# A change to a kernel

A Trainium2 kernel in Tile. Each change is traced through the code before it is run; then its result is given, and at the end why.

## The inputs

From the reference program:

~~~python
D_MODEL = 1024
BATCH = 1
SEQ = 2048
DEPTH = 1
N_MEM = 256
CONV_WIDTH = D_MODEL // 2
CONV_KERNEL = 31
RET_WIDTH = D_MODEL - CONV_WIDTH
RET_HEADS = 4
RET_HEAD_DIM = RET_WIDTH // RET_HEADS
RET_CHUNK = 128
ROPE_BASE = 10000.0
IN_COLS = 2 * CONV_WIDTH + 4 * RET_WIDTH
SPLITS = (CONV_WIDTH, 2 * CONV_WIDTH, 2 * CONV_WIDTH + RET_WIDTH,
          2 * CONV_WIDTH + 2 * RET_WIDTH, 2 * CONV_WIDTH + 3 * RET_WIDTH)
XATTN_HEADS = 4
XATTN_HEAD_DIM = D_MODEL // XATTN_HEADS
D_FF = 4 * D_MODEL
LN_EPS = 1e-5
DN_ALPHA = (2.0 * DEPTH) ** 0.25
DN_BETA = (8.0 * DEPTH) ** -0.25
kernel_name = "deepnorm_conformer_retention_hybrid"
_first_inputs = setup_inputs
_narrow_inputs = setup_inputs
~~~

The reference program's inputs, by name, type and shape:

~~~text
x: float32 [1, 2048, 1024]
mem: float32 [1, 256, 1024]
w_in: float32 [1, 1024, 3072]
conv_w: float32 [1, 31, 512]
conv_b: float32 [1, 512]
conv_ln_g: float32 [1, 512]
conv_ln_b: float32 [1, 512]
ret_gn_g: float32 [1, 512]
ret_gn_b: float32 [1, 512]
w_out: float32 [1, 1024, 1024]
ln1_g: float32 [1, 1024]
ln1_b: float32 [1, 1024]
w_xq: float32 [1, 1024, 1024]
w_xk: float32 [1, 1024, 1024]
w_xv: float32 [1, 1024, 1024]
w_xo: float32 [1, 1024, 1024]
ln2_g: float32 [1, 1024]
ln2_b: float32 [1, 1024]
w_up: float32 [1, 1024, 4096]
w_down: float32 [1, 4096, 1024]
ln3_g: float32 [1, 1024]
ln3_b: float32 [1, 1024]
~~~

## The kernel

This version passes the check below. Parts that the changes do not touch are left out, as marked.

~~~python
import math
from contextlib import ExitStack
import numpy as np
import concourse.bass as bass
import concourse.tile as tile
from concourse import mybir
from concourse.masks import make_identity
from concourse._compat import with_exitstack
F32 = mybir.dt.float32
F32R = mybir.dt.float32r
AF = mybir.ActivationFunctionType
ALU = mybir.AluOpType
PSUM = bass.MemoryType.PSUM
P = 128
D = 1024
S = 2048
KT = D // P
T = 1024
NH = S // T
CW = 512
TAPS = 31
HEADS = 4
HD = 128
NMEM = 256
XH = 4
DFF = 4096
FT = DFF // P
NBLK = FT // 4
EPS = 1e-5
ALPHA = 2.0 ** 0.25
BUFS = {"V": 3, "X": 16, "Ya": 10, "Yb": 6, "Z": 8, "R": 4, "B": 2, "Ha": 2, "Hb": 3, "Hc": 3}
@with_exitstack
def hybrid_layer(ctx: ExitStack, tc: tile.TileContext, a: dict, out: bass.AP):
# ... lines 34 to 36 left out
    def follow(ins, other):
        tc.add_manual_dep(ins.ins, other.ins.name,
                          mybir.DependencyInfo(mybir.DependencyClass.NoSync, mybir.DependencyReason.DATA),
                          reason="order as written")
    class Engine:
        def __init__(self, eng, kind):
            self.eng, self.kind, self.last = eng, kind, None
        def __getattr__(self, name):
            fn = getattr(self.eng, name)
            def op(*args, **kw):
                ins = fn(*args, **kw)
                if ordered[self.kind]:
                    if self.last is not None:
                        follow(ins, self.last)
                    self.last = ins
                return ins
            return op
    pe = Engine(nc.tensor, "pe")
    dve, act, pool = (Engine(e, "rest") for e in (nc.vector, nc.scalar, nc.gpsimd))
    scratch = ctx.enter_context(tc.tile_pool(name="scratch", bufs=1, space=bass.MemoryType.DRAM))
    cu_d = scratch.tile([4, P, S], F32, name="cu_d")
    rt_d = scratch.tile([4, P, S], F32, name="rt_d")
    x1_d = scratch.tile([S, D], F32, name="x1_d")
    x2_d = scratch.tile([S, D], F32, name="x2_d")
    xo_d = [scratch.tile([P, 7, 4, 512], F32, name=f"xo_d{h}") for h in range(NH)]
    h_d = [[scratch.tile([P, 2, 2, 2, 512], F32, name=f"h_d{h}_{b}") for b in range(NBLK)] for h in range(NH)]
    wuo_d = [[scratch.tile([P, 2, 512], F32, name=f"wuo_d{f}_{i}") for i in range(7)] for f in range(FT // 2)]
    wdo_d = [[scratch.tile([P, 2, 512], F32, name=f"wdo_d{f}_{i}") for i in range(7)] for f in range(FT // 2)]
    const = ctx.enter_context(tc.tile_pool(name="const", bufs=1))
    small = ctx.enter_context(tc.tile_pool(name="small", bufs=4))
    slots = ctx.enter_context(tc.tile_pool(name="slots", bufs=1))
    psum = ctx.enter_context(tc.tile_pool(name="psum", bufs=1, space=PSUM))
    def sb(tag, shape, name, dtype=F32):
        return slots.tile(shape, dtype, name=name, tag=tag, bufs=BUFS[tag])
    def pp(name, cols=512):
        return psum.tile([P, cols], F32, name=name, tag="p", bufs=3)
    def pt_(name):
        return psum.tile([P, 512], F32, name=name, tag="t", bufs=1)
    def psm(name, cols=512):
        return psum.tile([P, cols], F32, name=name, tag="s", bufs=2)
    def pw(name):
        return psum.tile([P, 512], F32, name=name, tag="w", bufs=2)
    last_load = [None]
    def load(dst, src):
        i = sp.dma_start(dst, src)
        if last_load[0] is not None:
            follow(i, last_load[0])
        last_load[0] = i
        return i
    ident = const.tile([P, P], F32, name="ident")
    make_identity(nc, ident)
    eps_t = const.tile([P, 1], F32, name="eps_t")
    pool.memset(eps_t, EPS)
    mhalf = const.tile([P, 4], F32, name="mhalf")
    pool.memset(mhalf, -0.5)
    def matmul(ps, lhsT, rhs, start, stop, **kw):
        pe.matmul(ps, lhsT=lhsT, rhs=rhs, start=start, stop=stop, **kw)
    def transpose(dst, src):
        pe.transpose(dst, src, ident)
    def passes(ps, lhi, llo, rhi, rlo, first, last, **kw):
        matmul(ps, lhi, rhi, first, False, **kw)
        matmul(ps, lhi, rlo, False, False, **kw)
        matmul(ps, llo, rhi, False, last, **kw)
    def run(units, hooks):
        hooks = sorted(hooks, key=lambda q: q[0])
        for i, unit in enumerate(units):
            while hooks and hooks[0][0] <= i:
                hooks.pop(0)[1]()
            unit()
        for _, fn in hooks:
            fn()
    def lo_pool(lo, raw, hi):
        shape = raw.shape
        if len(shape) == 2 and shape[1] > 512:
            for o in range(0, shape[1], 512):
                lo_pool(lo[:, o:o + 512], raw[:, o:o + 512], hi[:, o:o + 512])
        elif len(shape) == 3 and shape[1] * shape[2] > 512:
            for o in range(0, shape[1], shape[1] // 2):
                q = slice(o, o + shape[1] // 2)
                pool.tensor_tensor(lo[:, q, :], raw[:, q, :], hi[:, q, :].bitcast(F32), op=ALU.subtract)
        else:
            pool.tensor_tensor(lo, raw, hi.bitcast(F32), op=ALU.subtract)
    def lo_dve(lo, raw, hi):
        dve.tensor_tensor(lo, raw, hi.bitcast(F32), op=ALU.subtract)
    def half_stats(src, st, i):
        if st is None:
            st = small.tile([P, 2, 6], F32, name="st", tag="st")
        dve.bn_stats(st[:, i, :], src[:, i * 512:(i + 1) * 512])
        return st
    def mean_rstd(src, width, st=None):
        n = width // 512
        if st is None:
            for i in range(n):
                st = half_stats(src, st, i)
        mv = small.tile([P, 2], F32, name="mv", tag="mv")
        dve.bn_aggr(mv, st[:, :n, :])
        rs = small.tile([P, 1], F32, name="rs", tag="rs")
        pool.tensor_tensor(rs, mv[:, 1:2], eps_t, op=ALU.add)
        pool.tensor_tensor(rs, rs, mhalf[:, :1], op=ALU.pow)
        return mv, rs
    def norm(z, st=None):
        norm_late(z, st)()
    def norm_late(z, st=None):
        mv, rs = mean_rstd(z, D, st)
        nb = small.tile([P, 1], F32, name="nb", tag="nb")
        pool.tensor_scalar(nb, mv[:, 0:1], rs, -1.0, op0=ALU.mult, op1=ALU.mult)
        return lambda: act.activation(z, z, AF.Identity, scale=rs, bias=nb)
    def affine(z, g, b, dst, cut=512):
        for eng, sl in ((dve, slice(0, cut)), (pool, slice(cut, 1024)))[:1 if cut == D else 2]:
            eng.tensor_tensor(z[:, sl], z[:, sl], g[:, sl], op=ALU.mult)
            eng.tensor_tensor(z[:, sl], z[:, sl], b[:, sl], op=ALU.add)
        return sp.dma_start(dst, z)
    def layer_norm(z, g, b, dst):
        norm(z)
        return affine(z, g, b, dst)
    def layer_norm_last(z, g, b, dst, st):
        mv, rs = mean_rstd(z, D, st)
        nb = small.tile([P, 1], F32, name="nb", tag="nb")
        pool.tensor_scalar(nb, mv[:, 0:1], rs, -1.0, op0=ALU.mult, op1=ALU.mult)
        sl = slice(704, 1024)
        act.activation(z[:, sl], z[:, sl], AF.Identity, scale=rs, bias=nb)
        pool.tensor_tensor(z[:, sl], z[:, sl], g[:, sl], op=ALU.mult)
        pool.tensor_tensor(z[:, sl], z[:, sl], b[:, sl], op=ALU.add)
        for q in (slice(0, 352), slice(352, 704)):
            dve.scalar_tensor_tensor(z[:, q], z[:, q], mv[:, 0:1], g[:, q], op0=ALU.subtract, op1=ALU.mult)
            dve.scalar_tensor_tensor(z[:, q], z[:, q], rs, b[:, q], op0=ALU.mult, op1=ALU.add)
            sp.dma_start(dst[:, q], z[:, q])
        act.dma_start(dst[:, sl], z[:, sl])
    convw = const.tile([P, 4, TAPS], F32, name="convw")
    convb = const.tile([P, 4], F32, name="convb")
    halo = const.tile([P, 4, TAPS - 1], F32, name="halo")
    mask = const.tile([P, P], F32, name="mask")
    vsc = const.tile([P, HEADS], F32, name="vsc")
    epsn = const.tile([P, HEADS], F32, name="epsn")
    gng = const.tile([P, HEADS], F32, name="gng")
    gnb = const.tile([P, HEADS], F32, name="gnb")
    def load_consts():
        load(convw, a["conv_w"])
        load(convb, a["conv_b"])
        load(mask, a["mask"])
        load(vsc, a["vsc"])
        load(epsn, a["epsn"])
        load(gng, a["ret_gn_g"])
        load(gnb, a["ret_gn_b"])
        dve.tensor_scalar(convw, convw, 0.5, None, op0=ALU.mult)
        dve.tensor_scalar(gng, gng, 0.5, None, op0=ALU.mult)
        dve.tensor_scalar(gnb, gnb, 0.5, None, op0=ALU.mult)
    pending = []
    turn = [0]
    def pump(n):
        for _ in range(n):
            if not pending:
                return
            turn[0] += 1
            q = pending[turn[0] % min(2, len(pending))]
            q.pop(0)()
            if not q:
                pending.remove(q)
    def taps(n, units):
        return [((2 * i + 1) * units // (2 * n), lambda: pump(1)) for i in range(n)]
    def queue_conv(h, c, tb, u):
        state = {}
        o = tb * 512
        def first():
            state["acc"] = pw("cacc")
            dve.tensor_scalar(state["acc"], u[:, o:o + 512], convw[:, c, 0:1], convb[:, c:c + 1],
                              op0=ALU.mult, op1=ALU.add)
        def tap(k):
            dve.scalar_tensor_tensor(state["acc"], u[:, o + k:o + k + 512], convw[:, c, k:k + 1],
                                     state["acc"], op0=ALU.mult, op1=ALU.add)
        def last():
            tap(TAPS - 1)
            ev = sb("Z", [P, 512], "cev")
            act.copy(ev, state["acc"])
            t0 = h * T + o
            sp.dma_start(cu_d[c, :, t0:t0 + 512], ev)
# ... lines 213 to 215 left out
    def raw_ahead(upto):
        while fed[0] < min(upto, len(feed)):
            feed[fed[0]].append(feed[fed[0]][0]())
            fed[0] += 1
    def split_next():
        raw_ahead(fed[1] + 4)
        _, split, raw = feed[fed[1]]
        fed[1] += 1
        split(raw)
    def feed_x(h, tb, k):
        def go():
            raw = sb("R", [P, 2, 512], "xraw")
            t0 = h * T + tb * 512
            load(raw, a["xT"][:, k:k + 2, t0:t0 + 512])
            return raw
        def split(raw):
            hi = sb("X", [P, 2, 512], "xhi", F32R)
            lo = sb("X", [P, 2, 512], "xlo", F32R)
            act.copy(hi, raw)
            (lo_pool if h else lo_dve)(lo, raw, hi)
            xall.setdefault((h, tb), []).append((hi, lo))
        feed.append([go, split])
    def feed_w(i, k):
        def go():
            raw = sb("R", [P, 2, 384], "wraw")
            _, c, part = groups[i]
            load(raw, a["w_in"][c + 4 * part][:, k:k + 2, :])
            return raw
        def split(raw):
            hi = sb("Ya" if k < 6 else "Yb", [P, 2, 384], "whi", F32R)
            lo = sb("Ya" if k < 4 else "Yb", [P, 2, 384], "wlo", F32R)
            act.copy(hi, raw)
            lo_pool(lo, raw, hi)
            wq.setdefault(i, []).append((hi, lo))
        feed.append([go, split])
    def feed_out(k):
        def go():
            raw = sb("R", [P, D], "worw")
            load(raw, a["w_out"][k])
            return raw
        def split(raw):
            hi = sb("X", [P, D], "wohi", F32R)
            lo = sb("X", [P, D], "wolo", F32R)
            act.copy(hi, raw)
            (lo_dve if k < 4 and k % 2 else lo_pool)(lo, raw, hi)
            wout[k] = (hi, lo)
        feed.append([go, split])
# ... lines 263 to 265 left out
    def stages():
        cur = later[:]
        later.clear()
        return cur
    def head_tile(h, hd, tt, wg, sg, gn, extra):
# ... lines 271 to 276 left out
        def unit(k):
            xh, xl = xt[k // 2]
            wh, wl = wg[k // 2]
            passes(ps, xh[:, k % 2, tk], xl[:, k % 2, tk], wh[:, k % 2, :], wl[:, k % 2, :], k == 0, k == KT - 1)
# ... lines 281 to 283 left out
        def v4(t):
            return t.rearrange("p (g s d) -> p g s d", g=2, s=2)
        def tab(i):
            return aux[:, i, :].rearrange("p (s d) -> p s d", s=2).unsqueeze(1).broadcast_to([P, 2, 2, 64])
# ... lines 288 to 291 left out
        qkb = sb("Hb", [P, 512], "qkb")
# ... lines 293 to 297 left out
        if j == 0:
            gn["yr"] = sb("B", [P, 2, 512], "yr")
            gn["bst"] = small.tile([P, 4, 6], F32, name="bst", tag="bst")
            gn["mv"] = small.tile([P, 4, 2], F32, name="mv4", tag="mv4")
        yr, bst, mv4 = gn["yr"], gn["bst"], gn["mv"]
        ysb = yr[:, 0, :]
        def s1():
            pt = pt_("pt")
            transpose(pt[:, 0:P], qk[:, 0:P])
            transpose(pt[:, P:2 * P], qk[:, P:2 * P])
            act.copy(qkT, pt[:, 0:256])
            psW = psm("psW", P)
            matmul(psW, qk[:, P:2 * P], vt, True, True)
            if gi == 0:
                act.copy(new, psW)
            else:
                dve.scalar_tensor_tensor(new, old, cd[hd], psW, op0=ALU.mult, op1=ALU.add)
        def s2():
            psS = psm("psS", P)
            matmul(psS, qkT[:, P:2 * P], qkT[:, 0:P], True, True)
            dve.scalar_tensor_tensor(sT, psS, 1.0 / cd[hd], mask, op0=ALU.mult, op1=ALU.mult)
            later.append((2, s3))
        def s3():
# ... lines 321 to 329 left out
            rs4 = small.tile([P, 4], F32, name="rs4", tag="rs4")
# ... lines 331 to 334 left out
        def s4():
            rs4 = gn["rs"]
            for i in range(4):
                y = ysb[:, i * P:(i + 1) * P]
                dve.tensor_scalar(y, y, mv4[:, i, 0:1], rs4[:, i:i + 1], op0=ALU.subtract, op1=ALU.mult)
            later.append((6, s5))
        def s5():
            pyt = pt_("pyt")
            for i in range(4):
                transpose(pyt[:, i * P:(i + 1) * P], ysb[:, i * P:(i + 1) * P])
            r = yr[:, 1, :]
            act.activation(r, pyt, AF.Identity, scale=gng[:, hd:hd + 1], bias=gnb[:, hd:hd + 1])
            tb = tt // 4
            pool.tensor_tensor(r, r, sg[:, tb * 512:(tb + 1) * 512], op=ALU.mult)
            t0 = h * T + tb * 512
            sp.dma_start(rt_d[hd, :, t0:t0 + 512], r)
        later.append((4, s1))
        later.append((8, s2))
    NT = S // P
    wout = {}
    def bcast(tag, names, width):
        t = sb(tag, [P, len(names), width], "bc_" + names[0])
        for i, n in enumerate(names):
            load(t[:, i, :], a[n].partition_broadcast(P))
        return [t[:, i, :] for i in range(len(names))]
    order = [4, 5, 6, 7, 0, 1, 2, 3]
    blk = {}
    ready = {}
    clgb = []
    def load_b(tt):
        if tt % 2 == 0:
            t0 = tt * P
            for nm, src in (("c", cu_d), ("r", rt_d)):
                blk[nm, tt] = blk[nm, tt + 1] = sb("Ya", [P, 4, 256], nm + "blk")
                load(blk[nm, tt], src[:, :, t0:t0 + 256].rearrange("c p t -> p c t"))
        xr = sb("Z", [P, D], "xr")
        load(xr, a["x"][tt * P:(tt + 1) * P, :])
        ready[tt] = [xr]
    def prep_b(tt, bank):
        cblk = blk.pop(("c", tt))
        tk = slice((tt % 2) * P, (tt % 2 + 1) * P)
        pt = bank("bt")
        for c in range(4):
            transpose(pt[:, c * P:(c + 1) * P], cblk[:, c, tk])
        ready[tt] += [pt, *mean_rstd(pt, CW)]
    def prep_b1(tt):
        xr, pt, mv, rs = ready[tt]
        rblk = blk.pop(("r", tt))
        clg, clb = clgb
        tk = slice((tt % 2) * P, (tt % 2 + 1) * P)
        hhi = sb("Yb", [P, KT, P], "hhi", F32R)
        hlo = sb("Yb", [P, KT, P], "hlo", F32R)
        z = sb("Ha", [P, CW], "z")
        dve.scalar_tensor_tensor(z, pt, mv[:, 0:1], clg, op0=ALU.subtract, op1=ALU.mult)
        dve.scalar_tensor_tensor(z, z, rs, clb, op0=ALU.mult, op1=ALU.add)
        th = sb("Hb", [P, CW], "thb")
        act.activation(th, z, AF.Tanh, scale=0.5)
        act.copy(hhi[:, 4:8, :], rblk[:, :, tk])
        lo_pool(hlo[:, 4:8, :], rblk[:, :, tk], hhi[:, 4:8, :])
        def silu():
            dve.scalar_tensor_tensor(z, th, 1.0, z, op0=ALU.add, op1=ALU.mult)
        ready[tt] = [xr, hhi, hlo, z, silu]
    def prep_b2(tt):
        xr, hhi, hlo, z, _ = ready[tt]
        pb = psm("bt2")
        for c in range(4):
            transpose(pb[:, c * P:(c + 1) * P], z[:, c * P:(c + 1) * P])
        h2 = hhi[:, 0:4, :].rearrange("p c t -> p (c t)")
        l2 = hlo[:, 0:4, :].rearrange("p c t -> p (c t)")
        act.mul(h2, pb, 0.5)
        dve.scalar_tensor_tensor(l2, pb, 0.5, h2.bitcast(F32), op0=ALU.mult, op1=ALU.subtract)
    def out_b(tt, hooks):
        xr, hhi, hlo = ready.pop(tt)[:3]
        ps = [pp("po") for _ in range(2)]
        def unit(n, i):
            sl = slice(n * 512, (n + 1) * 512)
            k = order[i]
            whi, wlo = wout[k]
            passes(ps[n], hhi[:, k, :], hlo[:, k, :], whi[:, sl], wlo[:, sl], i == 0, i == KT - 1)
            if i == KT - 1:
                dve.scalar_tensor_tensor(xr[:, sl], xr[:, sl], ALPHA, ps[n], op0=ALU.mult, op1=ALU.add)
        if tt == 0:
            seq = [(n, i) for q in range(2) for n in range(2) for i in range(4 * q, 4 * q + 4)]
        else:
            seq = [(n, i) for n in range(2) for i in range(KT)]
        run([lambda q=q: unit(*q) for q in seq], hooks)
        layer_norm(xr, l1g, l1b, x1_d[tt * P:(tt + 1) * P, :])
    def load_cln():
        clgb.extend(bcast("Ya", ["conv_ln_g", "conv_ln_b"], CW))
        load_b(0)
    def tail_hooks(tt):
        hooks = {1: [(1, load_cln)], 5: [(1, lambda: prep_b(0, pp)), (7, lambda: prep_b1(0))],
                 6: [(3, lambda: ready[0][4]()), (5, lambda: load_b(1))], 7: [(1, lambda: prep_b2(0))]}
        return hooks.get(tt, [])
    mem = []
    def load_mem():
        for k in range(0, KT, 4):
            raw = sb("R", [P, 4, NMEM], "mraw")
            load(raw, a["memT"][:, k:k + 4, :])
            hi = sb("Ya", [P, 4, NMEM], "mhi", F32R)
            lo = sb("Ya", [P, 4, NMEM], "mlo", F32R)
            act.copy(hi, raw)
            lo_pool(lo, raw, hi)
            mem.append((hi, lo))
    def load_c(w, i, dve_lo, tag="Yb"):
        raw = sb("R", [P, D], "craw")
        load(raw, a[w][i])
        hi = sb(tag, [P, D], "chi", F32R)
        lo = sb(tag, [P, D], "clo", F32R)
        act.copy(hi, raw)
        (lo_dve if dve_lo else lo_pool)(lo, raw, hi)
        return hi, lo
    KP = range(0, KT, 2)
    groups = [(h, c, part) for h in range(NH) for c in range(4) for part in range(2)]
    wq = {}
    xall = {}
# ... lines 451 to 458 left out
    for k in order:
        feed_out(k)
    for _ in range(2 * len(KP)):
        split_next()
    load_consts()
    ordered["pe"] = ordered["rest"] = True
    for gi, (h, c, part) in enumerate(groups):
        wg = wq.pop(gi)
        if part == 0:
            u = sb("Z", [P, TAPS - 1 + T], "u")
            if h == 0:
                pool.memset(u[:, :TAPS - 1], 0.0)
            else:
                pool.tensor_copy(u[:, :TAPS - 1], halo[:, c, :])
            sg = sb("Z", [P, T], "sg")
            for tb in range(2):
                ps = [pp("pj") for _ in range(3)]
                th = sb("Z", [P, 2, 512], "th")
                o = TAPS - 1 + tb * 512
                def proj(j, k):
                    wh, wl = wg[k // 2]
                    xh, xl = xall[h, tb][k // 2]
                    w = slice(j * P, (j + 1) * P)
                    passes(ps[j], wh[:, k % 2, w], wl[:, k % 2, w], xh[:, k % 2, :], xl[:, k % 2, :],
                           k == 0, k == KT - 1)
                if gi == 0 and tb == 0:
                    seq = [(j, k) for k in range(KT) for j in (1, 0, 2)]
                else:
                    seq = [(j, k) for j in (1, 0, 2) for k in range(KT)]
                def gate_u():
                    act.activation(th[:, 0, :], ps[1], AF.Tanh, scale=0.5)
                    dve.scalar_tensor_tensor(u[:, o:o + 512], th[:, 0, :], 1.0, ps[0], op0=ALU.add, op1=ALU.mult)
                at = 24 if gi == 0 and tb == 0 else 16
                hooks = stages() + taps(14 if tb == 0 else 15, 24) + [(at, gate_u)]
                hooks += [(6 * i + 3, split_next) for i in range(4 if c == 0 else 2)]
                run([lambda q=q: proj(*q) for q in seq], hooks)
                act.activation(th[:, 1, :], ps[2], AF.Tanh, scale=0.5)
                pump(2)
                dve.scalar_tensor_tensor(sg[:, tb * 512:(tb + 1) * 512], th[:, 1, :], 1.0, ps[2],
                                        op0=ALU.add, op1=ALU.mult)
                queue_conv(h, c, tb, u)
            if h + 1 < NH:
                pool.tensor_copy(halo[:, c, :], u[:, T:T + TAPS - 1])
        else:
            gn = {}
            for tt in range(T // P):
                last = h == NH - 1 and c == 3
                hooks = tail_hooks(tt) if last else []
                if (tt < 4 and not last) or (tt >= 4 and c == 3):
                    hooks.append((2, split_next))
                head_tile(h, c, tt, wg, sg, gn, hooks)
    ordered["rest"] = False
    cw = []
    for tt in range(NT):
        hooks = stages()
        if tt + 2 < NT:
            load_b(tt + 2)
        if tt == 0:
            for k in range(4):
                split_next()
            hooks = [(n - n // 3, fn) for n, fn in hooks]
            hooks += [(n, lambda: [fn() for _, fn in stages()]) for n in (9, 12, 15)]
            l1g, l1b = [bcast("B", [n], D)[0] for n in ("ln1_g", "ln1_b")]
            hooks += [(1, lambda: prep_b(1, pp)), (4, lambda: prep_b1(1)), (5, lambda: ready[1][4]())]
        if tt + 2 < NT:
            at = 2 if tt else 11
            hooks += [(at, lambda tt=tt: prep_b(tt + 2, pt_)), (at + 3, lambda tt=tt: prep_b1(tt + 2)),
                      (at + 4, lambda tt=tt: ready[tt + 2][4]())]
        if tt + 1 < NT:
            hooks.append((9, lambda tt=tt: prep_b2(tt + 1)))
        out_b(tt, hooks)
        pump(12)
        if tt == 6:
            pump(4 * TAPS)
        if tt == NT - 4:
            load_mem()
            cw.append(load_c("w_xk", 0, False))
        if tt == NT - 2:
            cw.append(load_c("w_xk", 1, True, "Ya"))
            cw.append(load_c("w_xk", 2, False, "Ya"))
    ordered["pe"] = False
    kvT = {}
    for nm, w in (("k", "w_xk"), ("v", "w_xv")):
        tl = []
        for ct in range(KT):
            if nm == "k" and ct < len(cw):
                hi, lo = cw[ct]
            else:
# ... lines 547 to 550 left out
            for k in range(KT):
                mh, ml = mem[k // 4]
                c = slice(k * P, (k + 1) * P)
                passes(ps[:, :NMEM], hi[:, c], lo[:, c], mh[:, k % 4, :], ml[:, k % 4, :], k == 0, k == KT - 1)
            th, tlo = tl[-1][0][:, ct % 4, :], tl[-1][1][:, ct % 4, :]
            act.copy(th, ps[:, :NMEM])
            lo_dve(tlo, ps[:, :NMEM], th)
        kvT[nm] = tl
    qk_t = {}
    for hd in range(XH):
        wt = [load_c("w_xq", 2 * hd + i, i) for i in range(2)]
        n, o = hd // 2, slice((hd % 2) * NMEM, (hd % 2 + 1) * NMEM)
        for fp in range(KT // 2):
            if hd % 2 == 0:
                qk_t[fp, n] = (sb("X", [P, 2, 512], "qkh", F32R), sb("X", [P, 2, 512], "qkl", F32R))
            ps = pp("pc").rearrange("p (f m) -> p f m", f=2)
            for f in range(2):
                fs = slice((2 * fp + f) * P, (2 * fp + f + 1) * P)
                for i in range(2):
                    k = 2 * hd + i
# ... lines 571 to 574 left out
            act.copy(qh[:, :, o], ps)
            lo_dve(ql[:, :, o], ps, qh[:, :, o])
    vo = []
    def vo_tile(name):
        i = 2 * len(vo) + (name == "vol")
        return sb("Ya" if i < 10 else "Yb", [P, D], name, F32R)
    vh = [[("Ha", "Ha"), ("Hb", "Hc")], [("Hb", "Hb"), ("Hc", "Hc")]]
    for hd in range(XH):
        raws = []
        for i in range(2):
            raw = sb("R", [P, D], "oraw")
# ... lines 586 to 592 left out
        for n in range(2):
            sl = slice(n * 512, (n + 1) * 512)
            wt = []
            for i in range(2):
# ... lines 597 to 599 left out
                act.copy(hi, raws[i][:, sl])
                (lo_dve if i else lo_pool)(lo, raws[i][:, sl], hi)
                wt.append((hi, lo))
            for mt in range(2):
                ps = pp("pc")
                for i in range(2):
                    k = 2 * hd + i
                    th, tl = kvT["v"][k // 4]
                    ms = slice(mt * P, (mt + 1) * P)
                    passes(ps, th[:, k % 4, ms], tl[:, k % 4, ms], wt[i][0], wt[i][1], i == 0, i == 1)
                act.copy(outs[mt][0][:, sl], ps)
                lo_dve(outs[mt][1][:, sl], ps, outs[mt][0][:, sl])
    stage = {}
    probs = {}
    def d_load(tt):
        xr = sb("Z", [P, D], "xd")
        load(xr, x1_d[tt * P:(tt + 1) * P, :])
        stage[tt] = xr
    def d_in(tt, g):
        if g == 0:
            hi = sb("R", [P, KT, P], "dhi", F32R)
            lo = sb("R", [P, KT, P], "dlo", F32R)
# ... lines 622 to 628 left out
        act.copy(hs, pt)
        lo_dve(lo[:, g * 4:(g + 1) * 4, :].rearrange("p c t -> p (c t)"), pt, hs)
    def d_score(tt, n, ps, hooks):
        xr, hi, lo = stage[tt]
        def unit(k):
            qh, ql = qk_t[k // 2, n]
            passes(ps, hi[:, k, :], lo[:, k, :], qh[:, k % 2, :], ql[:, k % 2, :], k == 0, k == KT - 1)
        run([lambda k=k: unit(k) for k in range(KT)], hooks)
    def d_soft(tt, n, ps, pr, mx, sm):
        h2 = slice(2 * n, 2 * n + 2)
        dve.tensor_reduce(mx[:, h2], ps.rearrange("p (h m) -> p h m", h=2), op=ALU.max,
                          axis=mybir.AxisListType.X)
        dve.tensor_scalar(mx[:, h2], mx[:, h2], -1.0 / 16.0, None, op0=ALU.mult)
        for i in range(2):
            hd = 2 * n + i
            ms = slice(hd * NMEM, (hd + 1) * NMEM)
            act.activation(pr[:, ms], ps[:, i * NMEM:(i + 1) * NMEM], AF.Exp, scale=1.0 / 16.0,
                           bias=mx[:, hd:hd + 1], accum_out=sm[:, hd:hd + 1])
        dve.reciprocal(sm[:, h2], sm[:, h2])
        for i in range(2):
            hd = 2 * n + i
            ms = slice(hd * NMEM, (hd + 1) * NMEM)
            dve.tensor_scalar(pr[:, ms], pr[:, ms], sm[:, hd:hd + 1], None, op0=ALU.mult)
    ph = [[("Ha", "Ha"), ("Hb", "Hb")], [("Hb", "Hc"), ("Hc", "Hc")]]
    def d_probs(tt, g):
        pr, parts = probs[tt]
        pt = (psm if g else pt_)("dp")
        for c in range(4):
            o = (g * 4 + c) * P
            transpose(pt[:, c * P:(c + 1) * P], pr[:, o:o + P])
        ta, tb_ = ph[tt % 2][g]
        hi = sb(ta, [P, 512], "phi", F32R)
        lo = sb(tb_, [P, 512], "plo", F32R)
        act.copy(hi, pt)
        lo_dve(lo, pt, hi)
        parts.append((hi, lo))
    def d_out(tt, hooks=()):
        xr = stage.pop(tt)[0]
        parts = probs.pop(tt)[1]
        ps = [pp("po") for _ in range(2)]
        def unit(n, k):
            sl = slice(n * 512, (n + 1) * 512)
            hi, lo = parts[k // 4]
            c = slice((k % 4) * P, (k % 4 + 1) * P)
            passes(ps[n], hi[:, c], lo[:, c], vo[k][0][:, sl], vo[k][1][:, sl], k == 0, k == KT - 1)
            if k == KT - 1:
                dve.scalar_tensor_tensor(xr[:, sl], xr[:, sl], ALPHA, ps[n], op0=ALU.mult, op1=ALU.add)
        run([lambda q=(n, k): unit(*q) for n in range(2) for k in range(KT)], list(hooks))
        normed[tt] = xr
        return layer_norm(xr, l2g, l2b, x2_d[tt * P:(tt + 1) * P, :])
    normed = {}
    pair = {}
    def x2_turn(tt, g):
        xr = normed[tt]
        pt = (pt_ if g else psm)("xt")
        for c in range(4):
            o = (g * 4 + c) * P
            transpose(pt[:, c * P:(c + 1) * P], xr[:, o:o + P])
        if g:
            normed.pop(tt)
        h, j = tt // 8, tt % 8 // 2
        half = [slice(0, 512), slice(512, 1024)]
        def keep(i, t):
            sp.dma_start(xo_d[h][:, i - 1, :, j * P:(j + 1) * P], t.rearrange("p (k t) -> p k t", k=4))
        if g == 0:
            pair[tt % 2] = sb("V", [P, D], "xv")
        x0 = pair[0]
        if tt % 2 == 0:
            act.copy(x0[:, half[g]], pt)
            keep((1, 2)[g], x0[:, half[g]])
            return
        x1 = pair[1]
        if g == 0:
            ts = pair[2] = sb("V", [P, D], "xs")
            act.copy(x1[:, half[0]], pt)
            dve.tensor_tensor(ts[:, half[0]], pt, x0[:, half[0]], op=ALU.subtract)
            keep(5, ts[:, half[0]])
        else:
            ts = pair[2]
            act.copy(x1[:, half[1]], pt)
            keep(3, x1[:, half[1]])
            dve.tensor_tensor(ts[:, half[1]], pt, ts[:, half[0]], op=ALU.subtract)
            dve.tensor_tensor(x1[:, half[0]], pt, x1[:, half[0]], op=ALU.subtract)
            keep(6, ts[:, half[1]])
            keep(7, x1[:, half[0]])
            pool.tensor_tensor(x0[:, half[1]], x0[:, half[1]], ts[:, half[1]], op=ALU.subtract)
            keep(4, x0[:, half[1]])
    first_load = [True]
    def eload(dst, src):
        i = load(dst, src)
        if first_load[0]:
            follow(i, stores[NT - 4])
            first_load[0] = False
    TURN = [1, 2, 6, 7, 5, 3, 4]
    XTAG = {1: "X", 2: "X", 6: "X", 7: "X", 5: "Ya", 3: "Ya", 4: "Yb"}
    xo = {}
    def x_operand(h, i):
        parts = []
        for k in (0, 2):
            raw = sb("R", [P, 2, 512], "er")
            eload(raw, xo_d[h][:, i - 1, k:k + 2, :])
            hi = sb(XTAG[i], [P, 2, 512], "ehi", F32R)
            lo = sb(XTAG[i], [P, 2, 512], "elo", F32R)
            act.copy(hi, raw)
            (lo_dve if k else lo_pool)(lo, raw, hi)
            parts.append((hi, lo))
        xo[h, i] = parts
    def split(z, src, lo):
        act.copy(z[:, 0, :], src)
        lo(z[:, 1, :], src, z[:, 0, :])
    def keep_split(dst, z):
        sp.dma_start(dst, z.bitcast(F32))
    def left_sums(a11, a12, a21, a22, s1, s2, s4, eng):
        eng.tensor_tensor(s1, a21, a22, op=ALU.add)
        eng.tensor_tensor(s2, s1, a11, op=ALU.subtract)
        eng.tensor_tensor(a21, a11, a21, op=ALU.subtract)
        eng.tensor_tensor(s4, a12, s2, op=ALU.subtract)
        return {1: a11, 2: a12, 3: s4, 4: a22, 5: s1, 6: s2, 7: a21}
    wup = {}
    def up_weights(h, f):
        if h:
            def go(i):
                z = sb("Z", [P, 2, 512], "uo", F32R)
                eload(z.bitcast(F32), wuo_d[f][i - 1])
                wup[f, i] = z
            for i in TURN:
                go(i)
            return
        a0, a1 = sb("R", [P, D], "ur0"), sb("R", [P, D], "ur1")
        eload(a0, a["w_up"][2 * f])
        eload(a1, a["w_up"][2 * f + 1])
        sa, sc = sb("V", [P, D], "us"), sb("V", [P, 512], "us4")
        c0, c1 = slice(0, 512), slice(512, 1024)
        ops = left_sums(a0[:, c0], a0[:, c1], a1[:, c0], a1[:, c1], sa[:, c0], sa[:, c1], sc, pool)
        for i in TURN:
            z = sb("Z", [P, 2, 512], "uo", F32R)
            split(z, ops[i], lo_pool)
            keep_split(wuo_d[f][i - 1], z)
            wup[f, i] = z
    class Chain:
        pass
    def up_product(ps, c, i, start):
        w = wup.pop((c.f, i))
        x = xo[c.h, i]
        for k in range(4):
            hi, lo = x[k // 2]
            sl = slice(k * P, (k + 1) * P)
            passes(ps, w[:, 0, sl], w[:, 1, sl], hi[:, k % 2, :], lo[:, k % 2, :], start and k == 0, k == 3,
                   skip_group_check=True)
    def h_tile(c, f, tb):
        return sb("Hc" if f == tb else "Ha", [P, 512], "hs"), h_d[c.h][c.f // 2][:, c.f % 2, f, tb, :]
    def squared(c, f, tb, ps, snap):
        t, dst = h_tile(c, f, tb)
        if snap is None:
            act.activation(t, ps, AF.Relu)
            dve.scalar_tensor_tensor(t, ps, 0.0, t, op0=ALU.max, op1=ALU.mult)
        else:
            dve.tensor_tensor(t, ps, snap, op=ALU.add)
            dve.scalar_tensor_tensor(t, t, 0.0, t, op0=ALU.max, op1=ALU.mult)
        sp.dma_start(dst, t)
    def snapshot(ps):
        t = sb("Hb", [P, 512], "sn")
        act.copy(t, ps)
        return t
    def up_rest3(c):
        up_product(c.a, c, 3, False)
        squared(c, 0, 1, c.a, None)
    def up_rest4(c):
        up_product(c.c, c, 4, False)
        squared(c, 1, 0, c.c, c.s2)
    def up_phase(h):
        last = None
        for f in range(FT // 2):
            c = Chain()
            c.h, c.f = h, f
            up_weights(h, f)
            c.a = pp("ua")
            up_product(c.a, c, 1, True)
            s1 = snapshot(c.a)
            if last:
                up_rest3(last)
            b = pw("ub")
            up_product(b, c, 2, True)
            squared(c, 0, 0, b, s1)
            if last:
                up_rest4(last)
            up_product(c.a, c, 6, False)
            c.s2 = snapshot(c.a)
            c.c = psm("uc")
            up_product(c.c, c, 7, True)
            up_product(c.a, c, 5, False)
            s3 = snapshot(c.a)
            squared(c, 1, 1, c.c, s3)
            last = c
            if f == FT // 2 - 1 and h + 1 < NH:
                for i in TURN:
                    x_operand(h + 1, i)
        up_rest3(last)
        up_rest4(last)
    DTURN = [1, 2, 6, 7, 5, 4, 3]
    wdn = {}
    wn = [0]
    def down_weights(h, blk):
        fps = (2 * blk, 2 * blk + 1)
        ops = {}
        if h == 0:
            sc = sb("V", [P, D], "ds4")
            for n, f in enumerate(fps):
                b0, b1 = sb("R", [P, D], "dr0"), sb("R", [P, D], "dr1")
                eload(b0, a["w_down"][2 * f])
                eload(b1, a["w_down"][2 * f + 1])
                c0, c1 = slice(0, 512), slice(512, 1024)
                sa = sb("V", [P, D], "ds")
                t4 = sc[:, (c0, c1)[n]]
                pool.tensor_tensor(sa[:, c0], b0[:, c1], b0[:, c0], op=ALU.subtract)
                pool.tensor_tensor(sa[:, c1], b1[:, c1], sa[:, c0], op=ALU.subtract)
                pool.tensor_tensor(b0[:, c1], b1[:, c1], b0[:, c1], op=ALU.subtract)
                pool.tensor_tensor(t4, b1[:, c0], sa[:, c1], op=ALU.subtract)
                ops[f] = {1: b0[:, c0], 2: b1[:, c0], 3: b1[:, c1], 4: t4, 5: sa[:, c0], 6: sa[:, c1], 7: b0[:, c1]}
        for i in DTURN:
            for f in fps:
                z = sb("X" if wn[0] % 22 < 16 else "Yb", [P, 2, 512], "do", F32R)
                wn[0] += 1
                if h == 0:
                    split(z, ops[f][i], lo_dve if i in (3, 6) else lo_pool)
                    keep_split(wdo_d[f][i - 1], z)
                else:
                    eload(z.bitcast(F32), wdo_d[f][i - 1])
                wdn[f, i] = z
    def hidden(h, blk, g):
        raw = {}
        for n, (f, tb) in enumerate(((0, 0), (0, 1), (1, 1), (1, 0))):
            raw[f, tb] = sb(("Hb", "Hb", "Hb", "Ha")[n], [P, 2, 256], "hr")
            eload(raw[f, tb], h_d[h][blk][:, :, f, tb, g * 256:(g + 1) * 256])
        s1, s2, s4 = (sb("Hc", [P, 2, 256], n) for n in ("hs1", "hs2", "hs4"))
        ops = left_sums(raw[0, 0], raw[1, 0], raw[0, 1], raw[1, 1], s1, s2, s4, dve)
        out = {}
        for i in DTURN:
            z = sb("Ya", [P, 2, 2, 256], "ho", F32R)
            act.copy(z[:, 0], ops[i])
            (lo_dve if i in (2, 4) and h == 0 else lo_pool)(z[:, 1], ops[i], z[:, 0])
            out[i] = z
        return out
    acc = {}
    fresh = set()
    def load_acc(h):
        for tt in range(8):
            z = sb("Z", [P, D], "acc")
            eload(z, x2_d[h * T + tt * P:h * T + (tt + 1) * P, :])
            acc[h, tt] = z
            fresh.update({(h, tt, 0), (h, tt, 1)})
    def add_to(h, tt, n, ps):
        z = acc[h, tt][:, n * 512:(n + 1) * 512]
        if (h, tt, n) in fresh:
            fresh.discard((h, tt, n))
            dve.scalar_tensor_tensor(z, z, ALPHA, ps, op0=ALU.mult, op1=ALU.add)
        else:
            dve.tensor_tensor(z, z, ps, op=ALU.add)
    def down_group(h, blk, g, hop, qs, done):
        def product(ps, i, q, start):
            cols = slice(q * P, (q + 1) * P)
            z = hop[i]
            for n in range(2):
                w = wdn[2 * blk + n, i]
                passes(ps, z[:, 0, n, cols], z[:, 1, n, cols], w[:, 0, :], w[:, 1, :], start and n == 0, n == 1,
                       skip_group_check=True)
        banks = {}
        for i in DTURN:
            for q in qs:
                t0 = 4 * g + 2 * q
                if i == 1:
                    banks["a", q] = pp("da")
                elif i == 2:
                    banks["b", q] = pw("db")
                elif i == 7:
                    banks["c", q] = psm("dc")
                ps = banks["b" if i == 2 else "c" if i in (7, 4) else "a", q]
                product(ps, i, q, i in (1, 2, 7))
                tt, n = {1: (t0, 0), 2: (t0, 0), 6: (t0 + 1, 0), 7: (t0 + 1, 1), 5: (t0 + 1, 1), 4: (t0 + 1, 0),
                         3: (t0, 1)}[i]
                add_to(h, tt, n, ps)
                if done and i in (3, 4):
                    done(tt)
    def down_phase(h):
        load_acc(h)
        def done(tt):
            z = acc[h, tt]
            t0 = h * T + tt * P
            if h == NH - 1 and tt == 6:
                layer_norm_last(z, l3g, l3b, out[t0:t0 + P, :], half_stats(z, half_stats(z, None, 0), 1))
            else:
                layer_norm(z, l3g, l3b, out[t0:t0 + P, :])
        for blk in range(NBLK):
            down_weights(h, blk)
            for g in range(2):
                hop = hidden(h, blk, g)
                end = blk == NBLK - 1
                if end and h == NH - 1 and g == 1:
                    for q in range(2):
                        down_group(h, blk, g, hop, (q,), done)
                else:
                    down_group(h, blk, g, hop, (0, 1), done if end else None)
    for tt in range(3):
        d_load(tt)
    for tt in range(2):
        for g in range(2):
            d_in(tt, g)
    l2g, l2b = [bcast("B", [n], D)[0] for n in ("ln2_g", "ln2_b")]
    stores = {}
    ordered["pe"] = True
    for tt in range(NT + 1):
        ph0 = [(3, lambda: d_probs(tt - 1, 0)), (5, lambda: d_probs(tt - 1, 1))] if tt else []
        out_hooks = []
        if tt < NT:
            pr = sb("Z", [P, D], "pr")
            sm = small.tile([P, XH], F32, name="sm", tag="sm")
            mx = small.tile([P, XH], F32, name="mx", tag="mx")
            ps = pw("psc")
            d_score(tt, 0, ps, ph0)
            d_soft(tt, 0, ps, pr, mx, sm)
            ps = pw("psc")
            hooks = []
            if tt + 3 < NT:
                d_load(tt + 3)
            if tt + 2 < NT:
                hooks = [(3, lambda: d_in(tt + 2, 0)), (5, lambda: d_in(tt + 2, 1))]
            d_score(tt, 1, ps, hooks)
            d_soft(tt, 1, ps, pr, mx, sm)
            probs[tt] = (pr, [])
            if tt == NT - 1:
                for i in TURN[:4]:
                    x_operand(0, i)
                out_hooks = [(11, lambda: d_probs(tt, 0)), (13, lambda: d_probs(tt, 1))]
        if tt >= 2:
            out_hooks += [(4, lambda: x2_turn(tt - 2, 0)), (7, lambda: x2_turn(tt - 2, 1))]
        if tt >= 1:
            stores[tt - 1] = d_out(tt - 1, out_hooks)
    for i in TURN[4:]:
        x_operand(0, i)
    for g in range(2):
        x2_turn(NT - 1, g)
    up_phase(0)
    l3g, l3b = [bcast("B", [n], D)[0] for n in ("ln3_g", "ln3_b")]
    up_phase(1)
    for h in range(NH):
        down_phase(h)
def _constants():
    f32 = np.float32
    half = HD // 2
    inv = np.power(f32(10000.0), -np.linspace(0.0, 1.0, half, dtype=f32)).astype(f32)
    ang = (np.arange(S, dtype=f32)[:, None] * inv[None, :]).astype(f32)
    c, s = np.cos(ang).astype(f32), np.sin(ang).astype(f32)
    rope = np.stack([np.concatenate([c, c], 1), np.concatenate([-s, s], 1)], 1)
    rope = np.ascontiguousarray(rope.reshape(S // P, P, 2, HD))
    i = np.arange(P, dtype=np.float64)
    mask = (i[None, :] >= i[:, None]).astype(f32)
    lg = np.log1p(-2.0 ** (-5.0 - np.arange(HEADS, dtype=np.float64)))
    vsc = np.exp(-lg[None, :] * (i[:, None] + 1.0)).astype(f32)
    cn = np.exp(lg[None, :] * (i[:, None] + 1.0 + P)) * HD ** -0.5
    epsn = (EPS / (cn * cn)).astype(f32)
    return {"rope": rope, "mask": mask, "vsc": vsc, "epsn": epsn}
_ORDER = ["x", "xT", "memT", "w_in", "conv_w", "conv_b", "conv_ln_g", "conv_ln_b", "ret_gn_g", "ret_gn_b",
          "w_out", "ln1_g", "ln1_b", "w_xq", "w_xk", "w_xv", "w_xo", "ln2_g", "ln2_b", "w_up", "w_down",
          "ln3_g", "ln3_b", "rope", "mask", "vsc", "epsn"]
def kernel(**inputs):
    import concourse.bacc as _bacc
    from concourse.bass_utils import run_bass_kernel_spmd as _run
    v = {n: np.asarray(t) for n, t in inputs.items()}
    def tiles(w, cols):
        return w.reshape(KT, P, -1, cols).transpose(2, 1, 0, 3)
    w_in = v["w_in"][0].reshape(KT, P, 6, 4, P)
    groups = [w_in[:, :, [0, 1, 5], c] for c in range(4)] + [w_in[:, :, [2, 3, 4], c] for c in range(4)]
    lay = {
# ... lines 1002 to 1013 left out
        "w_xo": v["w_xo"][0].reshape(KT, P, D),
        "w_up": tiles(v["w_up"][0], P).reshape(FT, P, D),
        "w_down": v["w_down"][0].reshape(FT, P, D),
    }
    for n in ("conv_ln_g", "conv_ln_b", "ln1_g", "ln1_b", "ln2_g", "ln2_b", "ln3_g", "ln3_b"):
# ... lines 1019 to 1022 left out
    for n in _ORDER:
        arr = np.ascontiguousarray(lay[n])
        arrays[f"in_{n}_dram"] = arr
        aps[n] = nc.dram_tensor(f"in_{n}_dram", arr.shape, mybir.dt.from_np(arr.dtype), kind="ExternalInput").ap()
    out = nc.dram_tensor("out_0_dram", (S, D), F32, kind="ExternalOutput").ap()
# ... lines 1028 to 1032 left out
~~~

## The check

Each version is built for the chip and then run in the instruction-level simulator with its race detector on. The run must end, and the outputs must be finite and agree with the reference within bounds. A version can fail by a data race, a semaphore race, a deadlock, NaN or inf, wrong values, a read of memory that it has not written, or a refusal by the build. The simulator fills memory that was never written with NaN and refuses most reads of bytes that still belong to an earlier tile. Tile gives a tile its slot at its first write; tiles of one tag take their slots in the order in which the code first writes them, while other ready work may be reordered; a deadlock over slots is found when the kernel is built.

## Change 1, to the kernel above

~~~diff
--- before.py
+++ after.py
@@ -796,61 +796,75 @@
     def up_rest4(c):
         up_product(c.c, c, 4, False)
         squared(c, 1, 0, c.c, c.s2)
-    def up_phase(h):
+    def up_phase(h, extra, nxt):
         last = None
+        final = FT // 2 - 1
+        if h == 0:
+            up_weights(h, 0)
         for f in range(FT // 2):
             c = Chain()
             c.h, c.f = h, f
-            up_weights(h, f)
+            if f < final:
+                up_weights(h, f + 1)
+            elif h + 1 < NH:
+                up_weights(h + 1, 0)
+            end = nxt if f == final else lambda i: None
             c.a = pp("ua")
             up_product(c.a, c, 1, True)
+            end(1)
             s1 = snapshot(c.a)
             if last:
                 up_rest3(last)
+            for fn in extra.get(f, ()):
+                fn()
             b = pw("ub")
             up_product(b, c, 2, True)
+            end(2)
             squared(c, 0, 0, b, s1)
             if last:
                 up_rest4(last)
             up_product(c.a, c, 6, False)
+            end(6)
             c.s2 = snapshot(c.a)
             c.c = psm("uc")
             up_product(c.c, c, 7, True)
+            end(7)
             up_product(c.a, c, 5, False)
+            end(5)
             s3 = snapshot(c.a)
             squared(c, 1, 1, c.c, s3)
             last = c
-            if f == FT // 2 - 1 and h + 1 < NH:
-                for i in TURN:
-                    x_operand(h + 1, i)
         up_rest3(last)
+        nxt(3)
         up_rest4(last)
+        nxt(4)
     DTURN = [1, 2, 6, 7, 5, 4, 3]
     wdn = {}
     wn = [0]
-    def down_weights(h, blk):
-        fps = (2 * blk, 2 * blk + 1)
-        ops = {}
-        if h == 0:
-            sc = sb("V", [P, D], "ds4")
-            for n, f in enumerate(fps):
-                b0, b1 = sb("R", [P, D], "dr0"), sb("R", [P, D], "dr1")
-                eload(b0, a["w_down"][2 * f])
-                eload(b1, a["w_down"][2 * f + 1])
-                c0, c1 = slice(0, 512), slice(512, 1024)
-                sa = sb("V", [P, D], "ds")
-                t4 = sc[:, (c0, c1)[n]]
-                pool.tensor_tensor(sa[:, c0], b0[:, c1], b0[:, c0], op=ALU.subtract)
-                pool.tensor_tensor(sa[:, c1], b1[:, c1], sa[:, c0], op=ALU.subtract)
-                pool.tensor_tensor(b0[:, c1], b1[:, c1], b0[:, c1], op=ALU.subtract)
-                pool.tensor_tensor(t4, b1[:, c0], sa[:, c1], op=ALU.subtract)
-                ops[f] = {1: b0[:, c0], 2: b1[:, c0], 3: b1[:, c1], 4: t4, 5: sa[:, c0], 6: sa[:, c1], 7: b0[:, c1]}
-        for i in DTURN:
-            for f in fps:
+    sums = {}
+    def down_sums(blk):
+        sc = sb("V", [P, D], "ds4")
+        for n, f in enumerate((2 * blk, 2 * blk + 1)):
+            b0, b1 = sb("R", [P, D], "dr0"), sb("R", [P, D], "dr1")
+            eload(b0, a["w_down"][2 * f])
+            eload(b1, a["w_down"][2 * f + 1])
+            c0, c1 = slice(0, 512), slice(512, 1024)
+            sa = sb("V", [P, D], "ds")
+            t4 = sc[:, (c0, c1)[n]]
+            pool.tensor_tensor(sa[:, c0], b0[:, c1], b0[:, c0], op=ALU.subtract)
+            pool.tensor_tensor(sa[:, c1], b1[:, c1], sa[:, c0], op=ALU.subtract)
+            pool.tensor_tensor(b0[:, c1], b1[:, c1], b0[:, c1], op=ALU.subtract)
+            pool.tensor_tensor(t4, b1[:, c0], sa[:, c1], op=ALU.subtract)
+            sums[f] = {1: b0[:, c0], 2: b1[:, c0], 3: b1[:, c1], 4: t4, 5: sa[:, c0], 6: sa[:, c1], 7: b0[:, c1]}
+    def down_weights(h, blk, turn):
+        if h == 0 and turn[0] == 1:
+            down_sums(blk)
+        for i in turn:
+            for f in (2 * blk, 2 * blk + 1):
                 z = sb("X" if wn[0] % 22 < 16 else "Yb", [P, 2, 512], "do", F32R)
                 wn[0] += 1
                 if h == 0:
-                    split(z, ops[f][i], lo_dve if i in (3, 6) else lo_pool)
+                    split(z, sums[f][i], lo_dve if i in (3, 6) else lo_pool)
                     keep_split(wdo_d[f][i - 1], z)
                 else:
                     eload(z.bitcast(F32), wdo_d[f][i - 1])
@@ -871,8 +885,8 @@
         return out
     acc = {}
     fresh = set()
-    def load_acc(h):
-        for tt in range(8):
+    def load_acc(h, g):
+        for tt in range(4 * g, 4 * g + 4):
             z = sb("Z", [P, D], "acc")
             eload(z, x2_d[h * T + tt * P:h * T + (tt + 1) * P, :])
             acc[h, tt] = z
@@ -909,25 +923,32 @@
                 add_to(h, tt, n, ps)
                 if done and i in (3, 4):
                     done(tt)
-    def down_phase(h):
-        load_acc(h)
-        def done(tt):
-            z = acc[h, tt]
-            t0 = h * T + tt * P
-            if h == NH - 1 and tt == 6:
-                layer_norm_last(z, l3g, l3b, out[t0:t0 + P, :], half_stats(z, half_stats(z, None, 0), 1))
+    def done(h, tt):
+        z = acc[h, tt]
+        t0 = h * T + tt * P
+        if h == NH - 1 and tt == 6:
+            layer_norm_last(z, l3g, l3b, out[t0:t0 + P, :], half_stats(z, half_stats(z, None, 0), 1))
+        else:
+            layer_norm(z, l3g, l3b, out[t0:t0 + P, :])
+    steps = [(h, blk, g) for h in range(NH) for blk in range(NBLK) for g in range(2)]
+    hops = {}
+    def down_all():
+        for k, (h, blk, g) in enumerate(steps):
+            if blk == 0:
+                load_acc(h, g)
+            if k + 1 < len(steps):
+                hops[k + 1] = hidden(*steps[k + 1])
+            if blk + 1 < NBLK:
+                down_weights(h, blk + 1, DTURN[4:] if g else DTURN[:4])
+            elif h + 1 < NH:
+                down_weights(h + 1, 0, DTURN[4:] if g else DTURN[:4])
+            end = (lambda tt: done(h, tt)) if blk == NBLK - 1 else None
+            hop = hops.pop(k)
+            if k == len(steps) - 1:
+                for q in range(2):
+                    down_group(h, blk, g, hop, (q,), end)
             else:
-                layer_norm(z, l3g, l3b, out[t0:t0 + P, :])
-        for blk in range(NBLK):
-            down_weights(h, blk)
-            for g in range(2):
-                hop = hidden(h, blk, g)
-                end = blk == NBLK - 1
-                if end and h == NH - 1 and g == 1:
-                    for q in range(2):
-                        down_group(h, blk, g, hop, (q,), done)
-                else:
-                    down_group(h, blk, g, hop, (0, 1), done if end else None)
+                down_group(h, blk, g, hop, (0, 1), end)
     for tt in range(3):
         d_load(tt)
     for tt in range(2):
@@ -959,19 +980,24 @@
                 for i in TURN[:4]:
                     x_operand(0, i)
                 out_hooks = [(11, lambda: d_probs(tt, 0)), (13, lambda: d_probs(tt, 1))]
-        if tt >= 2:
+        if 2 <= tt < NT:
             out_hooks += [(4, lambda: x2_turn(tt - 2, 0)), (7, lambda: x2_turn(tt - 2, 1))]
         if tt >= 1:
             stores[tt - 1] = d_out(tt - 1, out_hooks)
     for i in TURN[4:]:
         x_operand(0, i)
-    for g in range(2):
-        x2_turn(NT - 1, g)
-    up_phase(0)
+    up_phase(0, {0: [lambda: x2_turn(NT - 2, 0), lambda: x2_turn(NT - 2, 1)],
+                 1: [lambda: x2_turn(NT - 1, 0), lambda: x2_turn(NT - 1, 1)]}, lambda i: x_operand(1, i))
     l3g, l3b = [bcast("B", [n], D)[0] for n in ("ln3_g", "ln3_b")]
-    up_phase(1)
-    for h in range(NH):
-        down_phase(h)
+    def first_down(i):
+        if i in DTURN[:5]:
+            down_weights(0, 0, [i])
+        if i == 3:
+            hops[0] = hidden(*steps[0])
+        if i == 4:
+            down_weights(0, 0, DTURN[5:])
+    up_phase(1, {}, first_down)
+    down_all()
 def _constants():
     f32 = np.float32
     half = HD // 2
~~~

### Trace

1. The diff, hunk by hunk.
 - `up_phase` fetches `up_weights` one trip ahead (tags `Z` 8, `R` 4, `V` 3), runs `extra` at `f` = 0 and 1, and calls `nxt(i)` after each product of the last trip.
 - `down_weights` is split into `down_sums` (`V`, `R`) and a `turn` list (`X` 16, `Yb` 6, counter `wn`).
 - `load_acc` loads 4 `Z` tiles per `g`.
 - `down_all` calls `hidden` one step ahead (`Hb` 3, `Ha` 2, `Hc` 3, `Ya` 10) and `down_weights` one block ahead.
 - `x2_turn(14, ·)` and `x2_turn(15, ·)` move into `up_phase(0)` (PSUM tags `s`, `t`; `V`; `xo_d[1]`).
 - `first_down` is the `nxt` of `up_phase(1)`; at `i == 3` it calls `hidden(0, 0, 0)`.
 - No new instruction kind, dtype, shape or `BUFS` entry appears. `d_in` is partly left out; the tracing below does not rest on it.

2. Orders that bind. `ordered["pe"] = True`, so matmuls and transposes keep written order. `ordered["rest"]` is False. Every `load`/`eload` has `follow(i, last_load[0])`, so loads are issued in written order. Tiles of one tag are first written in written order.

3. Do 14 `uo` tiles overrun the 8 `Z` slots? The first-write order is still 1,2,6,7,5,3,4 of trip `f`, then of `f+1`. TensorE consumes 1(f), 3(f−1), 2(f), 4(f−1), 6, 7, 5. Product 1(f+1) needs only 3(f), 4(f), 1(f+1) resident. The early tiles wait for slots, and TensorE frees those slots without needing them. At `f` = 0, `normed[14]` and `normed[15]` hold 2 slots, leaving 6. Product 1(0) and the transposes of tile 14 free two more, which covers tile 4(0).

4. The moved `x2_turn` and tag `V`. The order is `us`(0), `us4`(0), `us`(1), `us4`(1), `xv`(14), `us`(2), `us4`(2), `xv`(15), `xs`.
 - `xv`(14) needs both trip-0 tiles released, that is the splits 6, 5, 3 of trip 0, which step 3 allows.
 - `xs` needs `us`(2) and `us4`(2) released, so `uo` 3(2) must be written. Resident then: 1,2,6,7,5,3 of trip 2 plus 3,4 of trip 1, which is 8 at most.
 - Meanwhile `xt` of (15, 0) holds one `s` bank. `uc`(1) takes the bank that `uc`(0) gives up after `up_rest4`, and `uc`(2) the one of `uc`(1). One rotating bank suffices, so TensorE keeps moving.

5. Who writes the moved reads? `keep(...)` for tiles 14 and 15 writes `xo_d[1]` at `j` = 3 in trips 0 and 1. `x_operand(1, i)` reads it in trip 15. `up_weights(1, 0)` reads `wuo_d[0]`, written by `keep_split` in trip 0 of `h` = 0. Key `wup[0, i]` was popped long before. `hidden(0, 0, 0)` reads `h_d[0][0]`, written in trips 0 to 2 of `h` = 0. Every read has its writer earlier in the code.

6. Last trip of `h` = 0. The 7 `Z` loads of (1, 0) precede the `er` loads in the load chain. The seventh needs 3(15) released, and that product uses `xo[0, 3]`, already resident. `x_operand(1, 1)` takes the 4 `X` slots freed by product 1(15), and likewise for 2, 6, 7. This hand-over costs time only.

7. Last trip of `h` = 1, `first_down` for i = 1, 2, 6, 7, 5. `down_sums(0)` takes 3 `V` and 4 `R`, all free because `up_weights(1, ·)` uses neither. `wn` 0 to 9 are `X` tiles, two per product, and each product frees four. The supply exceeds the need.

8. The tail is written as `up_rest3(last)`, `nxt(3)`, `up_rest4(last)`. So `hidden(0, 0, 0)` now stands before `up_rest4`, while `c.s2`, an `Hb` tile, is unread. Its only reader is `squared(c, 1, 0, c.c, c.s2)`, namely `dve.tensor_tensor(t, ps, snap, op=ALU.add)`. There `t` comes from `sb("Hc" if f == tb else "Ha", ...)` with `f` = 1, `tb` = 0, so it is an `Ha` tile, and this add is its first write. Can all four `hr` tiles get slots?
 - `hidden` loads, in chain order: `raw[0,0]` `Hb`, `raw[0,1]` `Hb`, `raw[1,1]` `Hb`, `raw[1,0]` `Ha`.
 - `Hb` has 3 slots. `s1` and `s3` are released by their `squared` calls and go to `raw[0,0]` and `raw[0,1]`. The third slot is held by `c.s2`.
 - `raw[0,1]` is `a21`, read by `eng.tensor_tensor(s1, a21, a22, op=ALU.add)`, where `a22` is `raw[1,1]`. `raw[0,0]` is `a11`, read by `s2 = s1 − a11`, which needs that `s1`. Neither is released before `raw[1,1]` is loaded.
 - So `raw[1,1]` can only take the slot of `c.s2`.

9. Following that wait round. `c.s2` is released after the add that first writes the `Ha` tile `hs`. In written order the `Ha` tile `raw[1,0]` precedes `hs`, so its load must come first. That load follows the load of `raw[1,1]` through `follow(i, last_load[0])`. The load of `raw[1,1]` needs the slot of `c.s2`. The four waits form a ring. The second `Ha` slot being free does not break it, because the order of first writes blocks `hs`, not the count. Before the change every `hidden` came after the last `up_rest4`, with all `Hb` snapshots able to drain.

10. The remaining places.
 - `nxt(4)` adds `wn` 10 to 13. Step `k` = 0 adds `wn` 14 to 21 (2 `X`, 6 `Yb`), 22 in all, equal to 16 + 6.
 - At `k` = 1, `wn` 22 to 27 wait for `X` tiles of block 0, which the `g` = 1 products release in `DTURN` order.
 - `hops[k+1]`: 7 + 7 `Ya` tiles against 10 slots, written and consumed in `DTURN` order, so they rotate.
 - `down_sums` runs only when `turn[0] == 1`; `sums[f]` stays valid for `DTURN[4:]`, and the next `dr` loads wait for the splits that read the tiles in their slots.
 - `load_acc(1, 0)` at `k` = 16 takes `Z` slots freed by `done(0, 0..3)` at `k` = 14.
 - `end = (lambda tt: done(h, tt))` is used within the same trip, so `h` is current.

11. Weighing. Steps 3 to 7 and 10 show stalls only. The ring of steps 8 and 9 follows from printed lines and the stated ordering rules, and holds on every schedule. It is a deadlock over slots, which the build should find before anything is simulated. The forecast is a deadlock at `hops[0] = hidden(*steps[0])`, on `Hb` and `Ha`.

Verdict before the run: it deadlocks (chance of passing: 8 in 100).

### Result

The version deadlocked.

~~~text
DeadlockException: Deadlock detected!
Tile hr_16563 (needed by I-16564, InstDMACopy from kernel.py::81) is waiting for a slot of tag 'Hb' of pool 'slots' (bufs=3); all of that tag's slots are held by hr_16559, hr_16561, sn_16494.
If the tiles on a line above must be live at the same time, raise bufs= for their tag or give some of them another tag.
  line 1054, in kernel: with tile.TileContext(nc) as tc:
~~~

## Trying a fix

Steps 8 and 9 of the trace found this ring. The message's sn_16494 is the unread `c.s2`; hr_16559 and hr_16561 are `raw[0, 0]` and `raw[0, 1]`, and hr_16563, loaded by I-16564, is `raw[1, 1]`, the fourth claimant on the 3 `Hb` slots.

~~~diff
--- before.py
+++ after.py
@@ -993,7 +993,6 @@
         if i in DTURN[:5]:
             down_weights(0, 0, [i])
-        if i == 3:
+        if i == 4:
             hops[0] = hidden(*steps[0])
-        if i == 4:
             down_weights(0, 0, DTURN[5:])
     up_phase(1, {}, first_down)
~~~

At `i == 4` the call to `hidden` stands after `up_rest4`, so `hs` takes its `Ha` slot first and its add releases `c.s2` without any `hr` load. The seven `ho` tiles find `Ya` slots, since products 5 and 3 are already written. What could still show is a fault further on: the 22 `do` slots are filled exactly by 14 + 8 tiles, and `hidden` one step ahead rotates through 10 `Ya` slots. Both recount cleanly in `DTURN` order. Chance of passing: 85 in 100.

The patched version passed the check.

The run confirms that placing `hidden` after `up_rest4` cures the slot ring, and that the `do` and `ho` counts raise no further deadlock in this version; it was not run on a chip. The patch adds no dependency. It gives up only the place of the first `hidden` ahead of `up_rest4` in the written order; the later calls of `hidden` still stand one step ahead.

## Why change 1 failed

Two stated rules decide the case together: tiles of one tag are first written in the order of the code, and `follow(i, last_load[0])` keeps the loads in written order. A reader written after a prefetch may therefore be unable to free the slot that the prefetch needs. Before the change `down_phase` began only after the last `up_rest4`, so every snapshot's reader came before the first `hidden`.

On a chip. The build stops while the instructions are being ordered, so no program exists and nothing reaches a chip.

The trace in hindsight. Steps 8 and 9 decided it, and they hold. One detail of step 7 is false, without effect on the verdict: only products 1, 2, 6 and 7 free four `X` tiles each, while product 5 frees `Ya` tiles (`XTAG`); the 16 freed still exceed the 10 needed. Step 5 places the writes of `wuo_d[0]` in trip 0 of `h` = 0, but the diff calls `up_weights(h, 0)` before the loop; the writer still stands before the read. Steps 3 and 4 assumed that the `Z` and `V` tiles left by the attention stage are released; the patched version leaves those lines as they were and passed, so no deadlock on those tags stood behind the first fault.

To carry over. When a prefetch is moved ahead of a phase's last consumer, count the tiles of each shared tag that must be live together against `bufs`. For each tile still held, follow its reader back through first-write order per tag and any chained loads.
